# A change to a kernel

A Trainium2 kernel in raw Bass. Each change is traced through the code before it is run; then its result is given, and at the end why.

## The inputs

From the reference program:

~~~python
D_MODEL = 1024
BATCH = 1
SEQ = 256
DEPTH = 2
CHUNK = 64
N_MIXERS = 4
Q_BLOCK = 128
EPS = 1e-6
GMLP_CHUNK = 128
GMLP_WIDTH = 1024
GMLP_GROUPS = 8
GMLP_GROUP_DIM = GMLP_WIDTH // GMLP_GROUPS
DIFF_HEADS = 8
DIFF_HEAD_DIM = 64
DIFF_V_DIM = 2 * DIFF_HEAD_DIM
FOX_HEADS = 16
FOX_HEAD_DIM = 64
RNN_WIDTH = 1280
RNN_BLOCKS = 16
RNN_BLOCK_DIM = RNN_WIDTH // RNN_BLOCKS
RNN_CONV = 4
RGLRU_C = 8.0
D_FF = 2816
FFN_CONV = 3
REL_BUCKETS = 32
REL_MAX_DIST = 128
N_A = (DEPTH - 0 + N_MIXERS - 1) // N_MIXERS
N_B = (DEPTH - 1 + N_MIXERS - 1) // N_MIXERS
N_C = (DEPTH - 2 + N_MIXERS - 1) // N_MIXERS
N_D = (DEPTH - 3 + N_MIXERS - 1) // N_MIXERS
DEPTH_2 = 1
D_MIX = D_MODEL
MLA_HEADS = 8
MLA_NOPE = 64
MLA_ROPE = 32
MLA_V = 64
MLA_Q_RANK = 384
MLA_KV_RANK = 256
ROPE_BASE = 10000.0
MOBA_HEADS = 8
MOBA_HEAD_DIM = 64
MOBA_BLOCK = 256
MOBA_TOPK = 3
FFN_RES = 0.5
NEG_INF = -1e30
D_IN = sum(IN_SPLITS)
D_CAT = MLA_HEADS * MLA_V + MOBA_HEADS * MOBA_HEAD_DIM
def setup_inputs(seed=0):
    out = dict(first_inputs(seed))
    for name, value in second_inputs(seed + 1).items():
        if name != "x":
            out[name + "_2"] = value
    return out
def setup_inputs(seed=0):
    import zlib
    import numpy as np
    out = dict(_drawn_inputs(seed))
    spreads = {}
    factors = {'ffn_conv_b': 4.255,
     'ffn1_norm_2': 8.0,
     'mix_norm_2': 8.0,
     'mla_q_norm_2': 8.0,
     'mla_kv_norm_2': 8.0,
     'ffn2_norm_2': 23.134,
     'final_norm_2': 7.412}
    for name, (base, spread) in spreads.items():
        noise = np.random.default_rng([zlib.crc32(name.encode()), seed]).standard_normal(out[name].shape)
        drawn = base * np.exp(spread * noise) if base else spread * noise
        out[name] = __import__('jax').numpy.asarray(drawn.astype(out[name].dtype))
    for name, factor in factors.items():
        out[name] = (out[name] * factor).astype(out[name].dtype)
    return out
~~~

## The kernel

This version passes the check below. Parts that the changes do not touch are left out, as marked.

~~~python
import math
from contextlib import ExitStack
import concourse.bass as bass
from concourse import mybir
F32 = mybir.dt.float32
F32R = mybir.dt.float32r
I32 = mybir.dt.int32
ALU = mybir.AluOpType
ACT = mybir.ActivationFunctionType
AX_X = mybir.AxisListType.X
P = 128
T = 256
TT = T // P
D = 1024
KT = D // P
FF = 2816
NF = FF // P
W = 1024
RING = 6
EPS = 1e-6
NEG = -1.0e30
HEADS = 8
DIFF_D = 64
QD = 96
ROT = 64
Q_RANK, KV_RANK = 384, 256
# ... lines 27 to 32 stand in the diff
FFN1 = DIFF + 4 * KT
FFN2 = FFN1 + 3 * NF
MIX = FFN2 + 3 * NF
FFN3 = MIX + 32
PANELS = FFN3 + 3 * NF
STARTS = [GMLP, FFN0, DIFF, FFN1, FFN2, MIX, FFN3, PANELS]
POST = (1, 2, 3, 4)
# ... lines 40 to 47 left out
N_PAR = C_CONV + 2 * NF * 8
K_ID, K_PERM, K_MASK, K_INV = 0, P, 2 * P, 2 * P + SC
# ... lines 50 to 60 left out
def build_program(nc, io):
    with ExitStack() as ctx:
# ... lines 63 to 66 left out
        def sem(name):
            return ctx.enter_context(nc.semaphore(name))
# ... lines 69 to 72 left out
        XH = sb("x_high", [P, KT, T], F32R)
        XL = sb("x_low", [P, KT, T], F32R)
# ... lines 75 to 78 left out
        sq = sb("sq", [P, KT, T])
# ... lines 80 to 91 left out
        par = sb("par", [P, N_PAR])
        cst = sb("cst", [P, N_CST])
        ones = sb("ones", [P, P])
# ... lines 95 to 117 left out
        G = ps("G", [P, 2, 512])
        Y = ps("Y", [P, KT, T])
        Z = ps("Z", [P, 512])
        PB = ps("PB", [P, 512])
        Yb = Y[:].rearrange("p (b j) t -> p b (j t)", b=4)
        ident = cst[:, K_ID:K_ID + P]
        vg = big1[:].rearrange("p (t c) -> p t c", t=TT)
        u8 = big2[:].rearrange("p (k t) -> p k t", k=KT)
        wsT = big3[:, 0:D]
# ... lines 127 to 130 left out
        mlaV = big1[:, 1024:2048].rearrange("p (t c) -> p t c", t=TT)
        qT = big2[:].rearrange("p (e t) -> p e t", e=HEADS)
# ... lines 133 to 138 stand in the diff
        relw = otk[:].rearrange("p a b c -> p (a b c)")[0:32, 0:HEADS + REL]
        lamp = otk[:, 1, :, 0:DIFF_D]
# ... lines 141 to 143 left out
        ld = [sem(f"landed{s}") for s in range(RING)]
        hi = sem("high_split")
        lo = sem("low_split")
        used = sem("panels_used")
        x_in = [sem(f"x_in{k}") for k in range(4)]
        par_in, cst_in, ws_in, rel_in, pos_in, lam_in, out_sem = (
            sem(n) for n in ("par_in", "cst_in", "ws_in", "rel_in", "pos_in", "lam_in", "out_stored"))
        consts = sem("consts_set")
        ws_masked, rowsum_r, off_r = sem("ws_masked"), sem("rowsum_r"), sem("off_r")
        relt_ps, relt_r, rel_wr, rel_rd, bias_r = (
# ... lines 154 to 159 stand in the diff
        xr, cv0, cva, cv, ac_r, pr, hh, hl = (
            sem(n) for n in ("ffn_in", "tap2", "tap1", "conv_r", "gated", "product", "hid_high", "hid_low"))
        vg_r, mv_s, lnsd_r, vhat_r, ug_r, u_r, m_r, vp_r, s_r = (
            sem(n) for n in ("vg_r", "mean_var", "lnsd_r", "vhat_r", "ug_r", "u_r", "mixed_r", "vp_r", "s_r"))
        ah, al = sem("a_high_r"), sem("a_low_r")
        v_r, qk_r, sc_r, nm_r, ex_r, at_r, T_r, pt_r, pv_r, ov_r, ss_r, ot_r = (
            sem(n) for n in ("v_r", "qk_r", "scores_r", "negmax_r", "exp_r", "attn_r", "turned", "turned_r",
                             "pv_r", "ov_r", "ss_r", "out_turned"))
        ssd_r, on_r = sem("ssd_r"), sem("on_r")
        cu_r, csq_r, cms, cstd, cdiag, cbc, ch_r, cl_r, kr_ps, kr_r = (
            sem(n) for n in ("cu_r", "csq_r", "cms", "cstd", "cdiag", "cbc", "ch_r", "cl_r", "kr_ps", "kr_r"))
        kt_rot, qu_ps, qraw_r, qt_r, qp_r, q2_r, mq_r, mk_r, mlav_r = (
            sem(n) for n in ("kt_rot", "qu_ps", "qraw_r", "qt_r", "qp_r", "q2_r", "mq_r", "mk_r", "mlav_r"))
        ku_ps = sem("ku_ps")
        dv, pc, ac = sem("vector_chain"), sem("pool_chain"), sem("scalar_chain")
# ... lines 175 to 177 left out
        def linker(eng, s):
            n = [0]
            def link(ins):
                n[0] += 1
                ins.then_inc(s, 1)
                eng.wait_ge(s, n[0])
            return link
        Q_DONE = [(qu_ps, 1), (qu_ps, 2), (used, MIX + 20), (used, MIX + 21)]
        K_DONE = [(ku_ps, 1), (used, MIX + 22), (ku_ps, 2), (used, MIX + 23)]
        def seen_turns(a, m):
            return a if a < HEADS else HEADS + 2 * (a - HEADS) + m
        @block.sync
        def _(sp):
# ... lines 191 to 196 stand in the diff
                load(n, n)
            turns = PANELS // RING
            with sp.Fori(1, turns) as i:
                for j in range(RING):
                    sp.wait_ge(lo, i * RING + (j + 1 - RING))
                    load(i * RING + j, j)
            for n in range(turns * RING, PANELS):
                sp.wait_ge(lo, n + 1 - RING)
                load(n, n % RING)
            for k in range(4):
                sp.wait_ge(t_r, KT * len(POST) + 2 * k + 2)
                sp.dma_start(io["out"][:, 2 * k:2 * k + 2, :], u8[:, 2 * k:2 * k + 2, :]).then_inc(out_sem, 16)
            sp.wait_ge(out_sem, 64)
        @block.gpsimd
        def _(pool):
            link = linker(pool, pc)
# ... lines 213 to 217 left out
            g.memset(wsT.rearrange("p (g t) -> p g t", g=KT)[64:128, :, 0:64], 0.0).then_inc(ws_masked, 1)
# ... lines 219 to 257 left out
            def add_branch(b):
                for j in range(KT):
                    pool.wait_ge(t_r, KT * (b - 1) + j + 1)
                    g.tensor_tensor(h[:, j, :], h[:, j, :], u8[:, j, :], ALU.add).then_inc(h_r, 1)
            for b in POST:
                add_branch(b)
            pool.wait_ge(h_r, KT * len(POST))
# ... lines 265 to 273 left out
        def _(act):
# ... lines 275 to 278 left out
            def splits(first, last):
                for n in range(first, last + 1):
                    if n >= RING:
                        act.wait_ge(used, n - RING + 1)
                    split(n, n % RING, n // RING)
# ... lines 284 to 287 left out
            def stat(b, post):
                k = stat_at(b, post)
                act.wait_ge(st_ms, k + 1)
                s.activation(std[:], Z[:, 0:TT], ACT.Sqrt, bias=eps[:], scale=1.0 / D).then_inc(st_std, 1)
# ... lines 292 to 300 stand in the diff
                        act.wait_ge(x_in[j // 2], 16)
                    else:
                        act.wait_ge(h_r, KT * (b - 1) + j + 1)
# ... lines 304 to 312 stand in the diff
                    act.wait_ge(xr, f1)
                    for m in range(2):
# ... lines 315 to 317 left out
                    split_next(5)
                    act.wait_ge(cv, fc)
                    s.activation(wc[:, pf, 0, 0:T], wb[:, pf, 0, 0:T], ACT.Gelu_apprx_tanh).then_inc(ac_r, 1)
                else:
# ... lines 322 to 330 stand in the diff
                def static(f):
                    def split_next(c):
                        if base + 3 * f + c < PANELS:
                            splits(base + 3 * f + c, base + 3 * f + c)
                    c0 = C_CONV + (ph * NF + f) * 8
                    hidden(f % 2, ph * NF + f + 1, ph * NF + f + 1,
                           (lambda c: par[:, c0 + c:c0 + c + 1]) if with_conv else None, split_next)
# ... lines 338 to 340 left out
                with act.Fori(0, turns) as i:
                    for k in range(2):
                        n0 = base + 3 * (1 + k)
                        def split_next(c, n0=n0):
                            n = n0 + c
                            act.wait_ge(used, i * RING + (n - RING + 1))
                            split(None, n % RING, i + n // RING)
                        c0 = C_CONV + (ph * NF + 1 + k) * 8
                        f1 = i * 2 + (ph * NF + 2 + k)
                        hidden((1 + k) % 2, f1, f1,
                               (lambda c, c0=c0: par[:, bass.ds(i * 16 + (c0 + c), 1)]) if with_conv else None,
                               split_next)
# ... lines 353 to 363 left out
                                        accum_out=sm[:, b, 2 + m:3 + m])
                last.then_inc(ex_r, 1)
# ... lines 366 to 376 stand in the diff
                          io["lam"].to_broadcast([P, 4 * DIFF_D])).then_inc(lam_in, 16)
            act.wait_ge(consts, 1)
            act.wait_ge(par_in, 16)
# ... lines 380 to 392 stand in the diff
            for k in range(4):
                act.wait_ge(ug_r, k + 1)
# ... lines 395 to 399 left out
            for k in range(KT):
                act.wait_ge(s_r, k + 1)
                s.copy(AH[:, k, :], sq[:, k, :]).then_inc(ah, 1)
# ... lines 403 to 407 left out
            preload(ACT.Exp)
            s.activation(lams[:, 2:4], lams[:, 0:2], ACT.Exp).then_inc(lam_e, 1)
# ... lines 410 to 420 stand in the diff
                    splits(DIFF + 13 + 2 * k, DIFF + 14 + 2 * k)
                if k >= 2:
# ... lines 423 to 425 left out
                if k >= 2:
                    act.wait_ge(ov_r, k - 1)
                    for t in range(TT):
                        last = s.activation(sq[:, t, 0:P], otok[:, t, k - 2, :], ACT.Square,
# ... lines 430 to 434 left out
            for e in range(HEADS):
                act.wait_ge(ot_r, e + 1)
                s.activation(AH[:, e, :], (PB, Z)[e % 2][:, 0:T], ACT.Copy, scale=subg[:]).then_inc(ah, 1)
# ... lines 438 to 445 left out
            for k, (first, last_) in enumerate(((0, 2), (2, 4), (4, 5))):
                act.wait_ge(cu_r, k + 1)
                s.activation(csq[:, first:last_, :], craw[:, first:last_, :], ACT.Square).then_inc(csq_r, 1)
                splits(B + 7 + 2 * k, B + 8 + 2 * k) if k < 2 else None
            for k in range(5):
                g0 = (C_QN + k) if k < 3 else (C_KVN + k - 3)
                s.activation(CH[k], craw[:, k, :], ACT.Copy, scale=par[:, g0:g0 + 1]).then_inc(ch_r, 1)
# ... lines 453 to 455 left out
            s.activation(stdc[:, 2:4], Z[:, 6:8], ACT.Sqrt, bias=eps[:], scale=1.0 / KV_RANK).then_inc(cstd, 1)
            preload(ACT.Exp)
            splits(B + 12, B + 14)
            act.wait_ge(used, B + 10)
            for t in range(TT):
                s.activation(mobaV[:, t, :], Yb[:, t, :], ACT.Copy, scale=rt[:, t:t + 1]).then_inc(v_r, 1)
# ... lines 462 to 465 left out
            def raw_q(u):
# ... lines 467 to 469 left out
                s.copy(qraw[0:QD, :], G[0:QD, (7 + u) % 2, :]).then_inc(qraw_r, 1)
# ... lines 471 to 489 left out
            act.wait_ge(used, B + 24)
            for t in range(TT):
                s.activation(mlaV[:, t, :], G[:, 1 - t, :], ACT.Copy, scale=rtc[:, 2 + t:3 + t]).then_inc(mlav_r, 1)
# ... lines 493 to 507 left out
        def _(dve):
            v = nc.vector
            link = linker(dve, dv)
            def split(j):
                v.tensor_tensor(WL[:, j, :], raw[:, j, :], WH[:, j, :].bitcast(F32), ALU.subtract).then_inc(lo, 1)
            def splits(first, last):
                for n in range(first, last + 1):
                    dve.wait_ge(hi, n + 1)
                    split(n % RING)
            def stat(b, post):
                k = stat_at(b, post)
                dve.wait_ge(st_std, k + 1)
                link(v.reciprocal(rt[:], std[:]))
                for t in range(TT):
                    last = v.tensor_scalar(diag[:, t, :], ident, rt[:, t:t + 1], None, ALU.mult)
                last.then_inc(st_diag, 1)
                dve.wait_ge(st_bc, k + 1)
                link(v.tensor_copy(rbc[:], PB[:, 0:T]))
            def boundary(b):
                def low(j):
                    dve.wait_ge(xh_r, KT * b + j + 1)
                    g0 = PRE_G[b] + j
                    v.scalar_tensor_tensor(out=XL[:, j, :], in0=h[:, j, :], scalar=par[:, g0:g0 + 1],
# ... lines 531 to 540 stand in the diff
                                               in1=rbc[:], op0=ALU.mult, op1=ALU.mult).then_inc(t_r, 1)
                    elif j < KT and b > 0:
                        v.scalar_tensor_tensor(out=h[:, j, :], in0=Y[:, j, :], scalar=RESIDUAL[b],
# ... lines 544 to 551 stand in the diff
                        g0 = PRE_G[b] + j
                        v.scalar_tensor_tensor(out=u8[:, j, :], in0=h[:, j, :], scalar=par[:, g0:g0 + 1],
                                               in1=rbc[:], op0=ALU.mult, op1=ALU.mult).then_inc(t_r, 1)
            def spread(ap, n):
                return ap.unsqueeze(1).to_broadcast([ap.shape[0], n, ap.shape[1]])
            def hidden(pf, seen, f1, fc, conv, split_next):
# ... lines 558 to 564 stand in the diff
                        for m in range(2):
                            last = v.scalar_tensor_tensor(out=wb[:, pf, m, 0:T], in0=wa[:, pf, m, k:T + k],
                                                          scalar=conv(4 * m + k), in1=wb[:, pf, m, 0:T],
                                                          op0=ALU.mult, op1=ALU.add)
# ... lines 569 to 583 stand in the diff
                if with_conv:
                    v.memset(wa[:, :, :, 0:2], 0.0)
                def static(f):
                    def split_next(c):
                        if base + 3 * f + c < PANELS:
                            splits(base + 3 * f + c, base + 3 * f + c)
                    c0 = C_CONV + (ph * NF + f) * 8
                    hidden(f % 2, base + up_panel(f) + 1, ph * NF + f + 1, ph * NF + f + 1,
                           (lambda c: par[:, c0 + c:c0 + c + 1]) if with_conv else None, split_next)
                static(0)
                turns = 9 if last else 10
                with dve.Fori(0, turns) as i:
                    for k in range(2):
                        n0 = base + 3 * (1 + k)
                        def split_next(c, n0=n0):
                            n = n0 + c
                            dve.wait_ge(hi, i * RING + (n + 1))
                            split(n % RING)
# ... lines 602 to 608 left out
            def evac_qk(a, n_used, scale):
                g = a % 2 if a < HEADS else (a - 7) % 2
                dve.wait_ge(used, n_used)
                v.scalar_tensor_tensor(out=qk[:, a % 2, 0, :], in0=G[:, g, 0:T], scalar=scale, in1=rbc[:],
                                       op0=ALU.mult, op1=ALU.mult)
                v.tensor_tensor(qk[:, a % 2, 1, :], G[:, g, T:2 * T], rbc[:], ALU.mult).then_inc(qk_r, 1)
# ... lines 615 to 631 left out
            def weigh(a):
# ... lines 633 to 643 left out
                link(last)
                for q, (c0, c1) in enumerate(((0, P), (P, SC))):
                    last = v.scalar_tensor_tensor(out=wc[:, b, 0, c0:c1], in0=wb[:, b, 1, c0:c1],
                                                  scalar=lamc[:, q:q + 1], in1=wb[:, b, 0, c0:c1],
                                                  op0=ALU.mult, op1=ALU.add)
                last.then_inc(at_r, 1)
            dve.wait_ge(relt_ps, 1)
            v.tensor_copy(relt, Z[0:HEADS, 0:REL]).then_inc(relt_r, 1)
            dve.wait_ge(par_in, 16)
            dve.wait_ge(cst_in, 16)
# ... lines 654 to 680 stand in the diff
                last = v.tensor_scalar(vg[:, t, :], vg[:, t, :], lnmv[:, t, 0:1], lnr[:, t:t + 1],
                                       ALU.subtract, ALU.mult)
            last.then_inc(vhat_r, 1)
            def u_pair(k):
                dve.wait_ge(used, 10 + 2 * k)
                if k >= 2:
                    dve.wait_ge(u_r, k - 1)
                v.tensor_tensor(wa[:, k % 2, :, 0:T], G[:, k % 2, :].rearrange("p (m t) -> p m t", m=2),
# ... lines 689 to 707 left out
            def a_low(k):
                dve.wait_ge(ah, k + 1)
                v.tensor_tensor(AL[:, k, :], sq[:, k, :], AH[:, k, :].bitcast(F32), ALU.subtract).then_inc(al, 1)
            for k in range(KT):
                dve.wait_ge(u_r, k // 2 + 1)
                v.tensor_tensor(sq[:, k, :], sq[:, k, :], u8[:, k, :], ALU.mult).then_inc(s_r, 1)
# ... lines 714 to 720 left out
            link(v.tensor_tensor(lamp, lamrow[:, 0:4:2, :], lamrow[:, 1:4:2, :], ALU.mult))
            v.tensor_reduce(lams[:, 0:2], lamp, AX_X, ALU.add).then_inc(lam_s, 1)
            v.tensor_scalar(subg[:], par[:, C_SUB:C_SUB + 1], 1.0 - LAMBDA_INIT, None, ALU.mult)
            ffn(0, FFN0, True)
            dve.wait_ge(lam_e, 1)
# ... lines 726 to 732 stand in the diff
                    evac_qk(k, DIFF + 10 + 2 * k, DIFF_D ** -0.5)
                    splits(DIFF + 13 + 2 * k, DIFF + 13 + 2 * k)
                if 1 <= k <= HEADS:
                    combine(k - 1)
                if k < HEADS:
                    splits(DIFF + 14 + 2 * k, DIFF + 14 + 2 * k)
                if k >= 2:
                    dve.wait_ge(pv_r, k - 1)
                    for t in range(TT):
                        last = v.tensor_scalar(otok[:, t, k - 2, :], Z[:, T + t * P:T + (t + 1) * P],
# ... lines 743 to 769 left out
            for k in range(3):
                dve.wait_ge(used, B + 2 * k + 2)
# ... lines 772 to 775 left out
                else:
                    v.tensor_tensor(craw[:, 4, :], G[:, 0, 0:T], rbc[:], ALU.mult)
                    v.tensor_tensor(krt[:], G[:, 0, T:2 * T], rbc[:], ALU.mult).then_inc(cu_r, 1)
# ... lines 779 to 795 left out
            v.tensor_tensor(krt[ROT:QD, :], krt[ROT:QD, :], rot[ROT:QD, :], ALU.add).then_inc(kr_r, 1)
# ... lines 797 to 810 left out
            def outs(a):
# ... lines 812 to 891 left out
        def _(pe):
            mm = nc.tensor.matmul
            def ready(n):
                pe.wait_ge(hi, n + 1)
                pe.wait_ge(lo, n + 1)
            def product(out, j, c, w, xh, xl, first, last, skip=False):
# ... lines 898 to 918 stand in the diff
                    for t in range(TT):
                        xh, xl = XH[:, k, t * P:(t + 1) * P], XL[:, k, t * P:(t + 1) * P]
                        mm(outs[t], xh, hic, start=k == 0, stop=False)
# ... lines 922 to 962 stand in the diff
                        n0 = base + 5 + 3 * k
                        gate_up(i * RING + n0, k % 2, n0)
                        down(i * RING + (n0 + 2), (n0 + 2) % RING, (1 + k) % 2, i * 2 + (ph * NF + 2 + k),
                             False, False)
                n0 = base + 3 * NF - 1
                down(n0, n0 % RING, (NF - 1) % 2, (ph + 1) * NF, False, True)
            def scores(a):
# ... lines 970 to 972 left out
                for m in range(2):
                    if a < 12:
                        out = Yb[:, 2 * b + m, :]
# ... lines 976 to 995 left out
            def weigh_values(a, m):
# ... lines 997 to 999 left out
                if a < HEADS:
                    at, vals, c0, w = wc[:, a % 2, 1, :], vg[:, :, a * P:(a + 1) * P], 0, P
# ... lines 1002 to 1004 left out
                mm(Z[:, T + c0:T + c0 + w], at[:, 0:P], vals[:, 0, :], start=True, stop=True)
                mm(Z[:, T + P + c0:T + P + c0 + w], at[:, P:2 * P], vals[:, 0, :], start=True, stop=False)
                last = mm(Z[:, T + P + c0:T + P + c0 + w], at[:, 2 * P:3 * P], vals[:, 1, :], start=False, stop=True)
                if a < HEADS or m == 1:
                    last.then_inc(pv_r, 1)
            pe.wait_ge(consts, 1)
# ... lines 1011 to 1031 stand in the diff
                                      wsT[:, g * P:(g + 1) * P], start=True, stop=True)
                        if g % 2 == 1:
                            last.then_inc(m_r, 1)
                n = GMLP + 8 + k
                tile_out(n, n % RING, G[:, (k // 2) % 2, (k % 2) * T:(k % 2 + 1) * T])
            pe.wait_ge(vp_r, 1)
            for k in range(KT):
                pe.wait_ge(al, k + 1)
                n = GMLP + 16 + k
                rows_into_y(n, n % RING, AH[:, k, :], AL[:, k, :], k == 0, k == KT - 1)
# ... lines 1042 to 1055 stand in the diff
                        pe.wait_ge(qk_r, k - 1)
# ... lines 1057 to 1062 stand in the diff
                    pe.wait_ge(v_r, 4)
                if 1 <= k <= HEADS:
# ... lines 1065 to 1067 left out
            def head_out(e):
# ... lines 1069 to 1073 left out
                for t in range(TT):
                    last = nc.tensor.transpose((PB, Z)[e % 2][:, t * P:(t + 1) * P],
                                               otok[:, t, e, :], ident)
# ... lines 1077 to 1079 left out
            for k in range(KT):
                pe.wait_ge(al, HEADS + k + 1)
                n = DIFF + 24 + k
# ... lines 1083 to 1085 left out
            post(3)
            ffn(1, FFN1, 3)
# ... lines 1088 to 1098 stand in the diff
            rows_out = [Yb[:, 0, :], Yb[:, 1, :]]
            rows_step(B + 6, 0, rows_out)
            pe.wait_ge(csq_r, 3)
            for t in range(TT):
                for c0, ks in ((4, range(3)), (6, range(3, 5))):
                    for k in ks:
# ... lines 1105 to 1119 stand in the diff
                elif j == 1:
                    pe.wait_ge(kr_r, 1)
                elif j >= 2:
                    pe.wait_ge(qk_r, HEADS + j - 1)
                for m in range(2):
                    n = B + 10 + 2 * j + m
                    tile_out(n, n % RING, G[:, (j + 1) % 2, m * T:(m + 1) * T])
            def mla_q(u):
# ... lines 1128 to 1130 left out
                elif u == 1:
# ... lines 1132 to 1134 left out
                for m in range(2):
# ... lines 1136 to 1142 left out
                    if e % 3 == 2 or e == HEADS - 1:
                        last.then_inc(used, 1)
# ... lines 1145 to 1151 left out
            def mla_k(u):
# ... lines 1153 to 1164 left out
                last.then_inc(used if u % 2 == 1 else ku_ps, 1)
            def mla_v():
# ... lines 1167 to 1177 left out
                last.then_inc(used, 1)
# ... lines 1179 to 1193 left out
            pe.wait_ge(v_r, 6)
# ... lines 1195 to 1219 left out
            out_rows(5)
            pair_out(15)
# ... lines 1222 to 1235 stand in the diff
    import numpy as np
    g, u, d = _feature_panels(gate), _feature_panels(up), _row_panels(down)
# ... lines 1238 to 1241 left out
def _mix_panels(w_in, w_uq, w_ukv, w_out):
# ... lines 1243 to 1247 left out
    pairs = np.stack([mq, mk], axis=1).reshape(8, P, W)
    uq = np.zeros((3, P, W), w_uq.dtype)
# ... lines 1250 to 1259 left out
def _buckets():
    import numpy as np
    rel = np.arange(REL) - (T - 1)
# ... lines 1263 to 1280 left out
def kernel(**inputs):
# ... lines 1282 to 1298 left out
    params = np.concatenate(
# ... lines 1300 to 1318 left out
    io = {k[3:]: nc.dram_tensor(k, v.shape, mybir.dt.from_np(v.dtype), kind="ExternalInput").ap()
          for k, v in arrays.items()}
    io["out"] = nc.dram_tensor("out_y", (P, KT, T), F32, kind="ExternalOutput").ap()
# ... lines 1322 to 1325 left out
~~~

## The check

Each version is built for the chip and then run in the instruction-level simulator with its race detector on. The run must end, and the outputs must be finite and agree with the reference within bounds. A version can fail by a data race, a semaphore race, a deadlock, NaN or inf, wrong values, a read of memory that it has not written, or a refusal by the build. The simulator fills memory that was never written with NaN and refuses most reads of bytes that still belong to an earlier tile. The race detector takes semaphore waits and drains, with what follows from them, as order. Queue order serves between TensorE's matmuls and transposes, except in the row-tile case below; on another engine it does not order a compute instruction's write after an earlier compute instruction's read, whatever the distance. It also counts as data races, when nothing orders them, two engines on one PSUM bank and 32-partition quadrant, reads included; two matmuls from different row tiles of one tiling mode into one bank and quadrant; and two Pool instructions in which different Q7 cores both read or both write the same 16 partitions, the cores being counted from each operand's start partition. A wait on an engine's compute instruction covers its earlier compute instructions. Most reads of SBUF or PSUM bytes last written under another tensor's name are refused, padding included.

## Change 1, to the kernel above

~~~diff
--- before.py
+++ after.py
@@ -27,6 +27,7 @@
 SC = P + T
 LAMBDA_INIT = 0.8 - 0.6 * math.exp(-0.3 * 1)
 REL = 384
+WARM = 10
 GMLP = 0
 FFN0 = GMLP + 3 * KT
 DIFF = FFN0 + 3 * NF
@@ -133,6 +134,7 @@
         kT = big3[:].rearrange("p (e t) -> p e t", e=HEADS)
         craw = wa[:].rearrange("p a b c -> p (a b c)")[:, 0:5 * T].rearrange("p (k t) -> p k t", k=5)
         csq = wb[:].rearrange("p a b c -> p (a b c)")[:, 0:5 * T].rearrange("p (k t) -> p k t", k=5)
+        sqb = sq[:].rearrange("p (b j) t -> p b (j t)", b=4)
         qrot = sq[:, 0:2, :].rearrange("p e t -> p (e t)")
         qraw = sq[:, 2:4, :].rearrange("p e t -> p (e t)")
         CR, SR, rkv = sq[:, 4, :], sq[:, 5, :], sq[:, 6, :]
@@ -154,6 +156,7 @@
             sem(n) for n in ("relt_ps", "relt_r", "rel_written", "rel_read", "bias_r"))
         pos_r, ang_r, sin_r, tab_r, dist_r = (sem(n) for n in ("pos_r", "ang_r", "sin_r", "tables_r", "dist_r"))
         lam_s, lam_e, lam_r = sem("lam_sums"), sem("lam_exp"), sem("lam_r")
+        y_bank, y_acc = sem("y_bank"), sem("y_acc")
         h_r, ysq, t_r, xh_r, xl_r, hsq = (
             sem(n) for n in ("h_r", "ysq", "t_r", "xh_r", "xl_r", "hsq"))
         st_ms, st_std, st_diag, st_bc = (sem(n) for n in ("st_ms", "st_std", "st_diag", "st_bc"))
@@ -191,6 +194,7 @@
             panels = io["panels"]
             def load(n, j):
                 sp.dma_start(raw[:, j, :], panels[n]).then_inc(ld[j], 16)
+            sp.dma_start(par[:], io["params"]).then_inc(par_in, 16)
             for k in range(4):
                 sp.dma_start(h[:, 2 * k:2 * k + 2, :], io["x"][:, 2 * k:2 * k + 2, :]).then_inc(x_in[k], 16)
             for n in range(RING):
@@ -292,9 +296,12 @@
             def boundary(b):
                 preload(ACT.Sqrt)
                 if b in POST:
-                    act.wait_ge(used, STARTS[b])
-                    for j in range(KT):
-                        s.activation(sq[:, j, :], Y[:, j, :], ACT.Square).then_inc(ysq, 1)
+                    for q in range(4):
+                        if q < 3:
+                            act.wait_ge(y_bank, 3 * (b - 1) + q + 1)
+                        else:
+                            act.wait_ge(used, STARTS[b])
+                        s.activation(sqb[:, q, :], Yb[:, q, :], ACT.Square).then_inc(ysq, 1)
                     stat(b, True)
                 for j in range(KT):
                     if b == 0:
@@ -304,9 +311,15 @@
                     if b < 7:
                         s.activation(XH[:, j, :], h[:, j, :], ACT.Copy,
                                      scale=par[:, PRE_G[b] + j:PRE_G[b] + j + 1]).then_inc(xh_r, 1)
-                    s.activation(sq[:, j, :], h[:, j, :], ACT.Square).then_inc(hsq, 1)
+                    if b == 0 and j % 2 == 1:
+                        splits(j - 1, j)
+                    if b > 0:
+                        s.activation(sq[:, j, :], h[:, j, :], ACT.Square).then_inc(hsq, 1)
                 if b == 0:
-                    splits(0, RING - 1)
+                    for j in range(KT):
+                        s.activation(sq[:, j, :], h[:, j, :], ACT.Square).then_inc(hsq, 1)
+                if b == 2:
+                    splits(DIFF + 5, DIFF + 8)
                 stat(b, False)
             def hidden(pf, f1, fc, conv, split_next):
                 if conv:
@@ -322,9 +335,9 @@
                     act.wait_ge(xr, f1)
                     s.activation(wb[:, pf, 0, 0:T], wa[:, pf, 0, 2:T + 2], ACT.Silu).then_inc(ac_r, 1)
                     split_next(5)
-                split_next(6)
                 act.wait_ge(pr, f1)
                 s.copy(AH[:, pf, :], wc[:, pf, 1, 0:T]).then_inc(hh, 1)
+                split_next(6)
                 split_next(7)
             def ffn(ph, base, with_conv):
                 last = base + 3 * NF == PANELS
@@ -366,11 +379,10 @@
             def turned_out(a, m):
                 act.wait_ge(T_r, seen_turns(a, m) + 1)
                 s.copy(wc[:, a % 2, 1 if a < HEADS else m, :], PB[:, 0:SC]).then_inc(pt_r, 1)
-            act.dma_start(par[:], io["params"]).then_inc(par_in, 16)
+            act.dma_start(relw, io["rel"]).then_inc(rel_in, 16)
             act.dma_start(cst[:], io["consts"]).then_inc(cst_in, 16)
             act.dma_start(wsT, io["w_s"]).then_inc(ws_in, 16)
             act.dma_start(bsrow, io["b_s"].to_broadcast([P, D])).then_inc(ws_in, 16)
-            act.dma_start(relw[:], io["rel"]).then_inc(rel_in, 16)
             act.dma_start(posi[:, 0:T], io["pos_row"].to_broadcast([P, T])).then_inc(pos_in, 16)
             act.dma_start(posi[:, T:T + TT], io["pos_col"]).then_inc(pos_in, 16)
             act.dma_start(lamrow[:].rearrange("p a b -> p (a b)"),
@@ -380,13 +392,13 @@
             boundary(0)
             preload(ACT.Gelu_apprx_tanh)
             act.wait_ge(st_diag, stat_at(0, False) + 1)
-            for c in range(2):
-                splits(6 if c == 0 else 9, 8 if c == 0 else 12)
-                act.wait_ge(used, 4 * c + 4)
-                for t in range(TT):
-                    s.activation(vg[:, t, c * 512:(c + 1) * 512], G[:, t, :] if c == 0 else Yb[:, t, :],
+            splits(KT, 11)
+            act.wait_ge(used, 2 * 4)
+            for t in range(TT):
+                for c in range(2):
+                    s.activation(vg[:, t, c * 512:(c + 1) * 512], Yb[:, 2 * c + t, :],
                                  ACT.Gelu_apprx_tanh, scale=rt[:, t:t + 1]).then_inc(vg_r, 1)
-            splits(13, 13)
+            splits(12, 13)
             act.wait_ge(mv_s, 1)
             s.activation(lnsd[:], lnmv[:, :, 1], ACT.Sqrt, bias=eps[:]).then_inc(lnsd_r, 1)
             preload(ACT.Gelu_apprx_tanh)
@@ -410,11 +422,11 @@
             boundary(2)
             preload(ACT.Exp)
             act.wait_ge(st_diag, stat_at(2, False) + 1)
+            splits(DIFF + 9, DIFF + 12)
+            act.wait_ge(used, DIFF + 8)
             for c in range(2):
-                splits(DIFF + 5 + 4 * c, DIFF + 8 + 4 * c)
-                act.wait_ge(used, DIFF + 4 * c + 4)
                 for t in range(TT):
-                    s.activation(vg[:, t, c * 512:(c + 1) * 512], G[:, t, :] if c == 0 else Yb[:, t, :],
+                    s.activation(vg[:, t, c * 512:(c + 1) * 512], Yb[:, 2 * c + t, :],
                                  ACT.Copy, scale=rt[:, t:t + 1]).then_inc(v_r, 1)
             for k in range(HEADS + 2):
                 if k < HEADS:
@@ -531,10 +543,16 @@
                                            in1=XH[:, j, :].bitcast(F32), op0=ALU.mult, op1=ALU.subtract)\
                         .then_inc(xl_r, 1)
                 if b in POST:
+                    dve.wait_ge(ysq, 4 * (b - 1) + 2)
+                    link(v.tensor_tensor(sqb[:, 0, :], sqb[:, 0, :], sqb[:, 1, :], ALU.add))
+                    dve.wait_ge(ysq, 4 * (b - 1) + 3)
+                    v.tensor_tensor(sqb[:, 0, :], sqb[:, 0, :], sqb[:, 2, :], ALU.add).then_inc(y_acc, 1)
                     stat(b, True)
-                elif b > 0:
-                    dve.wait_ge(used, STARTS[b])
                 for j in range(KT + 2):
+                    if b >= 5 and j in (0, 2, 4):
+                        dve.wait_ge(y_bank, 3 * (b - 1) + j // 2 + 1)
+                    elif b >= 5 and j == 6:
+                        dve.wait_ge(used, STARTS[b])
                     if j < KT and b in POST:
                         g0 = POST_G[b] + j
                         v.scalar_tensor_tensor(out=u8[:, j, :], in0=Y[:, j, :], scalar=par[:, g0:g0 + 1],
@@ -544,8 +562,10 @@
                                                in1=h[:, j, :], op0=ALU.mult, op1=ALU.add).then_inc(h_r, 1)
                     if j >= 2 and b < 7:
                         low(j - 2)
-                if b == 0:
-                    splits(0, RING - 1)
+                        if b == 0 and j % 2 == 1:
+                            splits(j - 3, j - 2)
+                if b == 2:
+                    splits(DIFF + 5, DIFF + 8)
                 stat(b, False)
                 if b == 7:
                     for j in range(KT):
@@ -558,7 +578,6 @@
                 dve.wait_ge(used, seen)
                 v.tensor_tensor(wa[:, pf, :, 2:T + 2], G[:, pf, :].rearrange("p (m t) -> p m t", m=2),
                                 spread(rbc[:], 2), ALU.mult).then_inc(xr, 1)
-                split_next(5)
                 if conv:
                     dve.wait_ge(cv0, fc)
                     for k, done in ((1, cva), (0, cv)):
@@ -569,15 +588,16 @@
                         last.then_inc(done, 1)
                         if k == 1:
                             dve.wait_ge(cva, fc)
-                    split_next(6)
+                    split_next(5)
                     dve.wait_ge(ac_r, f1)
                     v.tensor_tensor(wc[:, pf, 1, 0:T], wc[:, pf, 0, 0:T], wb[:, pf, 1, 0:T], ALU.mult).then_inc(pr, 1)
                 else:
-                    split_next(6)
+                    split_next(5)
                     dve.wait_ge(ac_r, f1)
                     v.tensor_tensor(wc[:, pf, 1, 0:T], wb[:, pf, 0, 0:T], wa[:, pf, 1, 2:T + 2], ALU.mult).then_inc(pr, 1)
                 dve.wait_ge(hh, f1)
                 v.tensor_tensor(AL[:, pf, :], wc[:, pf, 1, 0:T], AH[:, pf, :].bitcast(F32), ALU.subtract).then_inc(hl, 1)
+                split_next(6)
                 split_next(7)
             def ffn(ph, base, with_conv):
                 last = base + 3 * NF == PANELS
@@ -654,27 +674,26 @@
             boundary(0)
             dve.wait_ge(rowsum_r, 1)
             for k in range(KT):
-                r = Yb[:, 2 + k // 4, (k % 4) * P:(k % 4 + 1) * P]
+                r = G[:, k // 4, (k % 4) * P:(k % 4 + 1) * P]
                 last = v.scalar_tensor_tensor(out=off[:, k, :], in0=r, scalar=par[:, C_LNB + k:C_LNB + k + 1],
                                               in1=bsrow[:, k * P:(k + 1) * P], op0=ALU.mult, op1=ALU.add)
             last.then_inc(off_r, 1)
-            splits(6, 8)
+            splits(KT, 9)
             dve.wait_ge(pos_in, 32)
             v.tensor_scalar(posb[:, 0, :], posi[:], 12, None, ALU.arith_shift_right)
             link(v.tensor_scalar(posb[:, 1, :], posi[:], 4095, None, ALU.bitwise_and))
             v.tensor_copy(posf[:, 0, :], posi[:])
             v.tensor_copy(posf[:, 1:3, :], posb[:]).then_inc(pos_r, 1)
-            for c in range(2):
-                dve.wait_ge(vg_r, 2 * c + 2)
-                for t in range(TT):
+            splits(10, 11)
+            for t in range(TT):
+                for c in range(2):
+                    dve.wait_ge(vg_r, 2 * t + c + 1)
                     last = v.bn_stats(lnst[:, t, c, :], vg[:, t, c * 512:(c + 1) * 512])
-                if c == 0:
-                    splits(9, 12)
             link(last)
             for t in range(TT):
                 last = v.bn_aggr(lnmv[:, t, :], lnst[:, t, :, :])
             last.then_inc(mv_s, 1)
-            splits(13, 13)
+            splits(12, 13)
             dve.wait_ge(lnsd_r, 1)
             link(v.reciprocal(lnr[:], lnsd[:]))
             for t in range(TT):
@@ -726,7 +745,7 @@
             v.scalar_tensor_tensor(out=lams[:, 0:1], in0=lams[:, 3:4], scalar=-LAMBDA_INIT, in1=lams[:, 2:3],
                                    op0=ALU.add, op1=ALU.subtract).then_inc(lam_r, 1)
             boundary(2)
-            splits(DIFF + 5, DIFF + 12)
+            splits(DIFF + 9, DIFF + 12)
             dve.wait_ge(bias_r, 1)
             for k in range(HEADS + 2):
                 if k < HEADS:
@@ -898,21 +917,37 @@
                 mm(out, WH[:, j, c:c + w], xh, start=first, stop=False, skip_group_check=skip)
                 mm(out, WH[:, j, c:c + w], xl, start=False, stop=False, skip_group_check=skip)
                 return mm(out, WL[:, j, c:c + w], xh, start=False, stop=last, skip_group_check=skip)
-            def tile_out(n, j, out, b=None):
+            def tile_out(n, j, out):
                 ready(n)
                 for k in range(KT):
-                    if b is not None:
-                        pe.wait_ge(xl_r, KT * b + k + 1)
                     last = product(out, j, k * P, P, XH[:, k, :], XL[:, k, :], k == 0, k == KT - 1)
                 last.then_inc(used, 1)
-            def token_rows(n, outs, b=None):
-                for q in range(4):
-                    rows_step(n, q, outs, b)
-            def rows_step(n, q, outs, b=None):
-                ready(n + q)
-                j = (n + q) % RING
+            def squares_of(j):
+                for t in range(TT):
+                    last = mm(Z[:, t:t + 1], sq[:, j, t * P:(t + 1) * P], ones[:, 0:1],
+                              start=j == 0 and t == 0, stop=j == KT - 1, skip_group_check=True)
+                if j == KT - 1:
+                    last.then_inc(st_ms, 1)
+            def first_two(n, out0, out1, b):
+                ready(n)
+                ready(n + 1)
+                for k in range(KT):
+                    pe.wait_ge(xl_r, KT * b + k + 1)
+                    for m, out in enumerate((out0, out1)):
+                        last = product(out, (n + m) % RING, k * P, P, XH[:, k, :], XL[:, k, :],
+                                       k == 0 and m == 0, k == KT - 1, skip=True)
+                        if k == KT - 1:
+                            last.then_inc(used, 1)
+                    if k >= 1:
+                        pe.wait_ge(hsq, KT * b + k)
+                        squares_of(k - 1)
+                pe.wait_ge(hsq, KT * b + KT)
+                squares_of(KT - 1)
+            def rows_step(n, k0, outs, b=None):
+                ready(n)
+                j = n % RING
                 for k2 in range(2):
-                    k = 2 * q + k2
+                    k = k0 + k2
                     if b is not None:
                         pe.wait_ge(xl_r, KT * b + k + 1)
                     hic, loc = WH[:, j, k2 * 512:(k2 + 1) * 512], WL[:, j, k2 * 512:(k2 + 1) * 512]
@@ -922,41 +957,56 @@
                         mm(outs[t], xh, loc, start=False, stop=False)
                         last = mm(outs[t], xl, hic, start=False, stop=k == KT - 1)
                 last.then_inc(used, 1)
+            def all_rows(n, b):
+                for q in range(4):
+                    for c in range(2):
+                        if b in POST and q == 0:
+                            pe.wait_ge(t_r, KT * (b - 1) + 4 * c + 4)
+                        rows_step(n + 2 * q + c, 2 * q, [Yb[:, 2 * c + t, :] for t in range(TT)], b)
+                    if q >= 2:
+                        for j in range(4 * q - 8, 4 * q - 4):
+                            pe.wait_ge(hsq, KT * b + j + 1)
+                            squares_of(j)
             def rows_into_y(n, j, xh, xl, first, last):
                 ready(n)
                 for k in range(KT):
                     end = product(Y[:, k, :], j, k * P, P, xh, xl, first and k % 2 == 0, last, skip=True)
+                    if last and k in (1, 3, 5):
+                        end.then_inc(y_bank, 1)
                 end.then_inc(used, 1)
-            def sums(sem_in, n0):
-                for j in range(KT):
-                    pe.wait_ge(sem_in, n0 + j + 1)
-                    for t in range(TT):
-                        last = mm(Z[:, t:t + 1], sq[:, j, t * P:(t + 1) * P], ones[:, 0:1],
-                                  start=j == 0 and t == 0, stop=j == KT - 1, skip_group_check=True)
-                last.then_inc(st_ms, 1)
             def spread_out(b, post):
                 pe.wait_ge(st_diag, stat_at(b, post) + 1)
                 for t in range(TT):
                     last = mm(PB[:, t * P:(t + 1) * P], ones[:], diag[:, t, :], start=True, stop=True)
                 last.then_inc(st_bc, 1)
+            def warm(n):
+                for _ in range(n):
+                    mm(Z[:, P:2 * P], ones[:], ident, start=True, stop=True)
             def post(b):
-                sums(ysq, KT * (b - 1))
+                pe.wait_ge(y_acc, b)
+                for q in (0, 3):
+                    if q == 3:
+                        pe.wait_ge(ysq, 4 * b)
+                    for m in range(2):
+                        for t in range(TT):
+                            last = mm(Z[:, t:t + 1], sqb[:, q, m * T + t * P:m * T + (t + 1) * P], ones[:, 0:1],
+                                      start=q == 0 and m == 0 and t == 0, stop=q == 3 and m == 1,
+                                      skip_group_check=True)
+                last.then_inc(st_ms, 1)
                 spread_out(b, True)
-            def pre_sums(b):
-                sums(hsq, KT * b)
+                warm(WARM)
             def ffn(ph, base, b):
-                def gate_up(n, g, slot0, bb=None, between=None):
-                    tile_out(n, slot0 % RING, G[:, g, 0:T], bb)
-                    if between:
-                        between()
-                    tile_out(n + 1, (slot0 + 1) % RING, G[:, g, T:2 * T])
+                def gate_up(n, g, slot0):
+                    for m in range(2):
+                        tile_out(n + m, (slot0 + m) % RING, G[:, g, m * T:(m + 1) * T])
                 def down(n, j, pf, f1, first, last):
                     pe.wait_ge(hh, f1)
                     pe.wait_ge(hl, f1)
                     rows_into_y(n, j, AH[:, pf, :], AL[:, pf, :], first, last)
-                gate_up(base, 0, base, b, lambda: pre_sums(b))
+                first_two(base, G[:, 0, 0:T], G[:, 0, T:2 * T], b)
+                tile_out(base + 2, (base + 2) % RING, G[:, 1, 0:T])
                 spread_out(b, False)
-                gate_up(base + 2, 1, base + 2)
+                tile_out(base + 3, (base + 3) % RING, G[:, 1, T:2 * T])
                 down(base + 4, (base + 4) % RING, 0, ph * NF + 1, True, False)
                 with pe.Fori(0, (NF - 2) // 2) as i:
                     for k in range(2):
@@ -1011,21 +1061,19 @@
             pe.wait_ge(rel_in, 16)
             mm(Z[0:HEADS, 0:REL], relw[:, 0:HEADS], relw[:, HEADS:HEADS + REL], start=True, stop=True)\
                 .then_inc(relt_ps, 1)
-            token_rows(GMLP, [G[:, 0, :], G[:, 1, :]], 0)
             pe.wait_ge(relt_r, 1)
-            pre_sums(0)
+            all_rows(GMLP, 0)
             pe.wait_ge(ws_masked, 1)
-            mm(Yb[:, 2, :], ones[:], wsT[:, 0:512], start=True, stop=True)
-            mm(Yb[:, 3, :], ones[:], wsT[:, 512:1024], start=True, stop=True).then_inc(rowsum_r, 1)
+            for c in range(2):
+                last = mm(G[:, c, :], ones[:], wsT[:, c * 512:(c + 1) * 512], start=True, stop=True)
+            last.then_inc(rowsum_r, 1)
             spread_out(0, False)
-            token_rows(GMLP + 4, [Yb[:, 0, :], Yb[:, 1, :]])
-            pe.wait_ge(vg_r, 2)
+            pe.wait_ge(off_r, 1)
             for k in range(KT):
                 if k >= 4 and k % 2 == 0:
                     pe.wait_ge(ug_r, k // 2 - 1)
                 if k == 4:
                     pe.wait_ge(vhat_r, 1)
-                    pe.wait_ge(off_r, 1)
                     for g in range(KT):
                         for n in range(TT):
                             last = mm(Y[:, g, n * P:(n + 1) * P], vg[:, n, g * P:(g + 1) * P],
@@ -1042,14 +1090,7 @@
             post(1)
             ffn(0, FFN0, 1)
             post(2)
-            token_rows(DIFF, [G[:, 0, :], G[:, 1, :]], 2)
-            pre_sums(2)
-            rows_out = [Yb[:, 0, :], Yb[:, 1, :]]
-            rows_step(DIFF + 4, 0, rows_out)
-            spread_out(2, False)
-            for q in range(1, 4):
-                rows_step(DIFF + 4, q, rows_out)
-            pe.wait_ge(v_r, 2)
+            all_rows(DIFF, 2)
             for k in range(HEADS + 2):
                 if k < HEADS:
                     if k >= 2:
@@ -1057,6 +1098,8 @@
                     for m in range(2):
                         n = DIFF + 8 + 2 * k + m
                         tile_out(n, n % RING, G[:, k % 2, m * T:(m + 1) * T])
+                        if k == 0 and m == 0:
+                            spread_out(2, False)
                 if k >= 2:
                     turn(k - 2, 0)
                 if k == 1:
@@ -1088,11 +1131,10 @@
             post(4)
             ffn(2, FFN2, 4)
             B = MIX
-            tile_out(B, B % RING, G[:, 0, 0:T], 5)
-            pre_sums(5)
-            tile_out(B + 1, (B + 1) % RING, G[:, 0, T:2 * T])
-            spread_out(5, False)
+            first_two(B, G[:, 0, 0:T], G[:, 0, T:2 * T], 5)
             for k in range(2, 6):
+                if k == 3:
+                    spread_out(5, False)
                 if k == 4:
                     pe.wait_ge(cu_r, 1)
                 tile_out(B + k, (B + k) % RING, G[:, (k // 2) % 2, (k % 2) * T:(k % 2 + 1) * T])
@@ -1105,15 +1147,15 @@
                         last = mm(Z[:, c0 + t:c0 + t + 1], csq[:, k, t * P:(t + 1) * P], ones[:, 0:1],
                                   start=k == ks[0], stop=k == ks[-1])
             last.then_inc(cms, 1)
-            rows_step(B + 6, 1, rows_out)
+            rows_step(B + 7, 2, rows_out)
             pe.wait_ge(cu_r, 3)
             mm(G[:, 0, 0:T], cst[:, K_PERM:K_PERM + P], krt[:], start=True, stop=True).then_inc(kr_ps, 1)
-            rows_step(B + 6, 2, rows_out)
+            rows_step(B + 8, 4, rows_out)
             pe.wait_ge(cdiag, 1)
             for t in range(4):
                 last = mm(PB[:, t * P:(t + 1) * P], ones[:], diag[:, t, :], start=True, stop=True)
             last.then_inc(cbc, 1)
-            rows_step(B + 6, 3, rows_out)
+            rows_step(B + 9, 6, rows_out)
             def moba_pair(j):
                 if j == 0:
                     pe.wait_ge(cu_r, 3)
@@ -1222,14 +1264,16 @@
             out_rows(6)
             out_rows(7)
             ffn(3, FFN3, 6)
-            pre_sums(7)
+            for k in range(KT):
+                pe.wait_ge(hsq, KT * 7 + k + 1)
+                squares_of(k)
             spread_out(7, False)
 def _feature_panels(w):
     k, n = w.shape
     return w.reshape(k // P, P, n // P, P).transpose(2, 1, 0, 3).reshape(n // P, P, k)
 def _token_panels(w):
     k, n = w.shape
-    return w.reshape(k // 256, 2, P, n // 512, 512).transpose(3, 0, 2, 1, 4).reshape(-1, P, W)
+    return w.reshape(k // 256, 2, P, n // 512, 512).transpose(0, 3, 2, 1, 4).reshape(-1, P, W)
 def _row_panels(w):
     return w.reshape(-1, P, W)
 def _ffn_panels(gate, up, down):
~~~

### Trace

1. Hunks in order.
 - Adds `WARM`, the view `sqb` of `sq` as [P,4,512], and semaphores `y_bank`, `y_acc`.
 - `par` load moves to the sync queue; `rel` load becomes ACT's first DMA.
 - ACT `boundary`: post squares by Y bank (4 `ysq` each); block 0 splits panels 0..7 in the loop and squares afterwards; block 2 splits DIFF+5..8.
 - ACT and DVE `hidden`: split order moves.
 - GMLP and DIFF value evacuation: all four Y banks after 8 panels.
 - DVE `boundary`: adds squares in place, and waits bank by bank for b>=5. Row sums move to G.
 - PE: `first_two`, `squares_of`, `all_rows`, `warm`, new `post`; `spread_out` moves.
 - `_token_panels` order becomes (K step, column half).

2. Do the panel order and indices agree? With n=1024 the new transpose gives panel 2q+c. `rows_step(n + 2 * q + c, 2 * q, ...)` reads it with k=2q,2q+1. For q=3, c=1 that is panel 7, k=6,7. For MOBA values (n=512) one half exists, so B+6..B+9 with k0 0,2,4,6 match. Outputs are `Yb[:, 2*c+t]`, and the readers use `Yb[:, 2*c+t]`. Consistent.

3. Can startup deadlock? ACT issues XH 0,1 then `splits(0,1)`, and so on; at j=7 `splits(6,7)` waits `used` 1 and 2. Those come from panels 0 and 1, needing `xl_r` 2 and `lo` 2. DVE gives low(0), low(1), then `splits(0,1)` at j=3, then (2,3), (4,5), (6,7) at j=9. Raw slot 0 reloads panel 6 after `lo`>=1. ACT then squares; PE asks for `hsq` 4 only at q=2. After `st_ms`, ACT waits `st_diag`, splits 8..11 (`used` 3..6), then waits `used` 8. PE has all eight panels by then. DVE, past `st_bc` and `rowsum_r`, splits 8,9, then 10,11, then 12,13, in ACT's order. No cycle.

4. Are G and Y free in GMLP? Row sums write G banks 0 and 1; DVE reads them and raises `off_r`; PE waits `off_r` before panel GMLP+8 overwrites G. Y is rewritten only after `vhat_r`, which follows `mv_s`, hence all four `vg_r`. The `bn_stats` wait 2t+c+1 runs 1,2,3,4 in ACT's t-outer order. Z is reused after `relt_r`. Closed.

5. Does the early squaring collide with PE? In `rows_into_y` with last set, k=1,3,5 finish banks 0,1,2 and raise `y_bank`; k=7 raises `used`. ACT reads bank q while PE writes a later one. The Trainium skill's PSUM page puts collisions at bank × quadrant, so distinct banks are safe. Counts: b=1 needs 1..3, b=4 needs 10..12. Each final down or output panel adds three. GMLP's earlier `sq` readers end at `al`, which PE waits before that last panel.

6. Is the reduction right and ordered? For b=1 DVE waits `ysq` 2, adds bank 1 into bank 0, links, waits 3, adds bank 2, raises `y_acc` 1. PE sums bank 0 for both m and t, then waits `ysq` 4 and adds bank 3. The start flag is only on the first matmul; t=1 finds its bit clear and overwrites, as the skill's PSUM rules state. ACT rewrites `sq` only after `st_ms`, which covers PE's reads and, through `y_acc`, DVE's. Closed.

7. Does `warm` race on Z? It writes Z columns 128..255 after `spread_out` waited `st_diag`; that follows DVE's wait on `st_std`, so ACT's read of Z is over. `ident` reaches PE through the same DVE wait on `cst_in`. Both operands are written fp32. Closed.

8. Is `first_two` sound with two groups in one G bank? Only k=0,m=0 starts; the second half's first matmul overwrites cleared bits and never starts again, so nothing clears the first half. `used` rises once per panel. Panels base..base+4 were split by the preceding block's split 7 (base+63+7), so moving `spread_out` behind base+2 needs no panel DVE withholds. In MIX it comes after B+2, also split already.

9. Does `all_rows(DIFF, 2)` overwrite Y too soon? c=0 waits `t_r` 12, meaning Y[0..3] were read; c=1 waits 16. DVE may still read banks 2,3 while PE writes 0,1. Splits DIFF+5..8 on ACT need `used` DIFF..DIFF+3, supplied by FFN0's last panel, q=0 and q=1. Panel DIFF+8 is therefore ready before `spread_out(2)`, which frees DVE from `st_bc`; DIFF+9 is split next, needing `used` DIFF+4. The scores write Yb behind `v_r` 4 at k=1. No cycle.

10. Was a moved split guarding AH? In `hidden`, ACT now writes AH before split 6. For f+2 the preceding `split_next(5)` waits base+3f+6, past down f at count base+3f+5; `pr` also implies DVE's `used` wait of base+3f+7. At the tail, where the guard skips splits, `pr` still supplies it. AL is covered by the same DVE wait. DVE's read of its own `wb` or `wa` follows `ac_r`, which follows `cv` or `xr`. Splits 6 and 7 need `used` 3f+1 and 3f+2, the latter given by down f-1, whose operands exist. Closed.

11. Is the bank-wise residual for b>=5 safe? b=5 waits `y_bank` 13,14,15, then `used` MIX. DVE rewrites XL during PE's last panel, but that panel reads AH and AL, and earlier XL matmuls are before the increment. For b=6 the counts 16..18 need MIX's output rows to go through `rows_into_y` with its last flag; `out_rows` is left out, and nothing printed contradicts it.

12. Moved loads: ACT and DVE wait `par_in`, PE waits `rel_in`; `relw` is already a slice. Closed.

13. No fault stands. The riskiest new access is the read of Y banks before the panel completes, closed by `if last and k in (1, 3, 5): end.then_inc(y_bank, 1)`. The residual doubt is the hidden `out_rows`. The forecast is a pass.

Verdict before the run: it passes the check (chance of passing: 83 in 100).

### Result

The version passed the check.

## Why change 1 passed

A near version deadlocked:

~~~text
DeadlockException: Deadlock detected!
simulate(): machine quiescent with 53 timeline(s) still parked — deadlock:
  core 0 I-2039: parked on SemWait { wait: SyncWait { sync_type: semaphore, id: 148, ant_name: Some("st_bc"), wait_mode: sem_ge_imm, wait_value: Some(5), wait_reg: None }, receive_overhead_ns: 7 }
  core 0 I-256: parked on SemWait { wait: SyncWait { sync_type: semaphore, id: 141, ant_name: Some("t_r"), wait_mode: sem_ge_imm, wait_value: Some(17), wait_reg: None }, receive_overhead_ns: 35 }
[cut]
~~~

From that version to this one:

~~~diff
--- before.py
+++ after.py
@@ -320,5 +320,5 @@
                         s.activation(sq[:, j, :], h[:, j, :], ACT.Square).then_inc(hsq, 1)
                 if b == 2:
-                    splits(DIFF + 5, DIFF + 7)
+                    splits(DIFF + 5, DIFF + 8)
                 stat(b, False)
             def hidden(pf, f1, fc, conv, split_next):
@@ -423,5 +423,5 @@
             preload(ACT.Exp)
             act.wait_ge(st_diag, stat_at(2, False) + 1)
-            splits(DIFF + 8, DIFF + 12)
+            splits(DIFF + 9, DIFF + 12)
             act.wait_ge(used, DIFF + 8)
             for c in range(2):
@@ -566,5 +566,5 @@
                             splits(j - 3, j - 2)
                 if b == 2:
-                    splits(DIFF + 5, DIFF + 7)
+                    splits(DIFF + 5, DIFF + 8)
                 stat(b, False)
                 if b == 7:
@@ -746,5 +746,5 @@
                                    op0=ALU.add, op1=ALU.subtract).then_inc(lam_r, 1)
             boundary(2)
-            splits(DIFF + 8, DIFF + 12)
+            splits(DIFF + 9, DIFF + 12)
             dve.wait_ge(bias_r, 1)
             for k in range(HEADS + 2):
~~~

The easiest place to break was block 2. `spread_out(2, False)` was moved behind `tile_out` of panel DIFF+8, under `if k == 0 and m == 0:`. `tile_out` begins with `ready(n)`, which waits on both `hi` and `lo`, so both splits of DIFF+8 must be issued before either engine depends on that spread. `splits(DIFF + 5, DIFF + 8)` in both `boundary(2)` bodies, ahead of `stat(b, False)`, secures this.

In the near version both stopped at DIFF+7. DVE left DIFF+8 to `splits(DIFF + 8, DIFF + 12)` after `boundary(2)`. DVE's `stat` waits `st_bc`. Five statistics run up to there (0 pre, 1 post, 1 pre, 2 post, 2 pre), so the message's `st_bc` 5 is this wait. PE raises it only after DIFF+8, whose `lo` DVE had not issued: a cycle. The parked `t_r` 17 is Pool's `KT * (b - 1) + j + 1` for b=3, a later victim.

ACT's two lines must move too. With only DVE moved, DVE would wait for `hi` of DIFF+8 before raising `st_diag`, which ACT awaits (not run). The rule comes from the code: each side waits for an instruction queued behind the other's wait.

On a chip. No chip run of this version is shown, and a pass in the simulator leaves that open.

The trace in hindsight. The forecast was right, and step 9 decided it: "Panel DIFF+8 is therefore ready before `spread_out(2)`" is the fact the near version lacks.

Step 8 is false in "Panels base..base+4 were split by the preceding block's split 7 (base+63+7)". That holds for FFN2 and MIX, which follow an FFN. FFN0, FFN1 and FFN3 follow GMLP, DIFF and MIX, whose closing splits are in left-out lines.

Steps 5 and 11 also rest on left-out output rows, for the `y_bank` counts of DIFF and MIX; step 11 says so. The pass settles these doubts for the simulator, including the counts 16 to 18 for b=6.

To carry over. When a broadcast is moved behind a matmul panel to hide its latency, check that every engine which prepares that panel issues the preparation before its own wait on the broadcast, and that no engine waits for another's preparation that is queued behind a wait on the first engine's later work.
